# Gated delta-rule phase: the beta/|k|² row scale and how it enters the decay matrices for U and aT

A Trainium2 kernel in Tile, reviewed for correctness before it was run.

## The reference

~~~python
import math, functools
import jax, jax.numpy as jnp
from jax import lax
import numpy as np
D_MODEL = 2048
BATCH = 1
SEQ = 256
DEPTH = 2
CTX_LEN = 256
GRID_W = 64
EPS = 1e-6
SHORT_CONV = 3
A_DK = 128
A_DV = 128
A_HEADS = D_MODEL // 128
A_QK = A_HEADS * A_DK
A_WIDTH = A_HEADS * A_DV
DN_CHUNK = 64
B_WIDTH = D_MODEL
C_WIDTH = D_MODEL
C_GROUPS = D_MODEL // 128
C_CHUNK = 128
D_WIDTH = D_MODEL
D_GROUPS = 4
D_GW = D_WIDTH // D_GROUPS
POOL_RADII = (1, 2, 4, 8)
N_EVEN = (DEPTH + 1) // 2
N_ODD = DEPTH // 2
QKV_W = 2 * A_QK + A_WIDTH
EVEN_SPLITS = (QKV_W, QKV_W + A_WIDTH, QKV_W + A_WIDTH + 4 * A_HEADS,
               QKV_W + A_WIDTH + 4 * A_HEADS + B_WIDTH,
               QKV_W + A_WIDTH + 4 * A_HEADS + 2 * B_WIDTH,
               QKV_W + A_WIDTH + 4 * A_HEADS + 3 * B_WIDTH)
EVEN_COLS = QKV_W + A_WIDTH + 4 * A_HEADS + 4 * B_WIDTH
ODD_SPLITS = (2 * C_WIDTH, 3 * C_WIDTH, 3 * C_WIDTH + D_WIDTH)
ODD_COLS = 3 * C_WIDTH + 2 * D_WIDTH
kernel_name = 'hybrid_deltanet_shortconv_chunkmlp_pool_prefix_dit'
def _rmsnorm(x, w):
    xf = x.astype(jnp.float32)
    y = xf * lax.rsqrt(jnp.mean(xf * xf, axis=-1, keepdims=True) + EPS)
    return (y * w).astype(x.dtype)
def _layernorm(x, w, b):
    xf = x.astype(jnp.float32)
    mu = jnp.mean(xf, axis=-1, keepdims=True)
    xc = xf - mu
    var = jnp.mean(xc * xc, axis=-1, keepdims=True)
    return (xc * lax.rsqrt(var + EPS) * w + b).astype(x.dtype)
def _l2norm(x):
    return x * lax.rsqrt(jnp.sum(x * x, axis=-1, keepdims=True) + EPS)
def _dwconv(t, w):
    K = w.shape[0]
    r = K // 2
    L = t.shape[-2]
    tp = jnp.pad(t, [(0, 0)] * (t.ndim - 2) + [(r, r), (0, 0)])
    out = tp[..., 0:L, :] * w[0]
    for i in range(1, K):
        out = out + tp[..., i:i + L, :] * w[i]
    return out
def _centred_mean(t, r):
    L = t.shape[-2]
    cs = jnp.cumsum(t.astype(jnp.float32), axis=-2)
    cs = jnp.concatenate([jnp.zeros_like(cs[..., :1, :]), cs], axis=-2)
    idx = jnp.arange(L)
    hi = jnp.minimum(idx + r + 1, L)
    lo = jnp.maximum(idx - r, 0)
    s = cs[..., hi, :] - cs[..., lo, :]
    cnt = (hi - lo).astype(jnp.float32)[:, None]
    return (s / cnt).astype(t.dtype)
def _on_rows(fn, t, arg):
    Bn, L, C = t.shape
    rows = L // GRID_W
    return fn(t.reshape(Bn, rows, GRID_W, C), arg).reshape(Bn, L, C)
_conv_latent = functools.partial(_on_rows, _dwconv)
_mean_latent = functools.partial(_on_rows, _centred_mean)
def _gdn_chunk_scan(q, k, v, g, beta, s0):
    Bn, H, L, dk = q.shape
    dv = v.shape[-1]
    C = DN_CHUNK
    n = L // C
    q = q * (dk ** -0.5)
    kb = k * beta[..., None]
    vb = v * beta[..., None]
    rs = lambda t: t.reshape((Bn, H, n, C) + t.shape[3:])
    q, k, kb, vb, g = rs(q), rs(k), rs(kb), rs(vb), rs(g)
    gc = jnp.cumsum(g, axis=-1)
    tril = jnp.tril(jnp.ones((C, C), dtype=bool))
    strict = jnp.tril(jnp.ones((C, C), dtype=bool), -1)
    decay = jnp.exp(jnp.where(tril, gc[..., :, None] - gc[..., None, :], -jnp.inf))
    m = jnp.where(strict, jnp.einsum('bhnid,bhnjd->bhnij', kb, k) * decay, 0.0)
    eye = jnp.eye(C, dtype=jnp.float32)
    t_inv = lax.linalg.triangular_solve(eye + m, jnp.broadcast_to(eye, m.shape),
                                        left_side=True, lower=True, unit_diagonal=True)
    w = jnp.einsum('bhnij,bhnjd->bhnid', t_inv, kb * jnp.exp(gc)[..., None])
    u = jnp.einsum('bhnij,bhnjd->bhnid', t_inv, vb)
    a_intra = jnp.where(tril, jnp.einsum('bhnid,bhnjd->bhnij', q, k) * decay, 0.0)
    qg = q * jnp.exp(gc)[..., None]
    kg = k * jnp.exp(gc[..., -1:] - gc)[..., None]
    g_last = jnp.exp(gc[..., -1])
    def step(S, xs):
        w_i, u_i, a_i, qg_i, kg_i, gl_i = xs
        v_new = u_i - w_i @ S
        o = qg_i @ S + a_i @ v_new
        S = S * gl_i[..., None, None] + jnp.swapaxes(kg_i, -1, -2) @ v_new
        return S, o
    mv = lambda t: jnp.moveaxis(t, 2, 0)
    S, o = lax.scan(step, s0, (mv(w), mv(u), mv(a_intra), mv(qg), mv(kg), mv(g_last)))
    o = jnp.moveaxis(o, 0, 2).reshape(Bn, H, L, dv)
    return o, S
def _even_stream(p, conv, w_conv_qkv, a_log, dt_bias, w_conv_b):
    qkv, z_a, ab, b_g, c_g, h_b, z_b = jnp.split(p, EVEN_SPLITS, axis=-1)
    Bn, L, _ = p.shape
    qkv = jax.nn.silu(conv(qkv, w_conv_qkv))
    q, k, v = jnp.split(qkv, (A_QK, 2 * A_QK), axis=-1)
    heads = lambda t, d: jnp.swapaxes(t.reshape(Bn, L, A_HEADS, d), 1, 2).astype(jnp.float32)
    q = _l2norm(heads(q, A_DK))
    k = _l2norm(heads(k, A_DK))
    v = heads(v, A_DV)
    ab = jnp.transpose(ab.astype(jnp.float32).reshape(Bn, L, 4, A_HEADS), (2, 0, 3, 1))
    a_raw, b_raw = ab[:2], ab[2:]
    g = -jnp.exp(a_log.astype(jnp.float32))[:, None, :, None] * jax.nn.softplus(
        a_raw + dt_bias.astype(jnp.float32)[:, None, :, None])
    beta = jax.nn.sigmoid(b_raw)
    y_b = b_g * conv(c_g * h_b, w_conv_b) * jax.nn.silu(z_b)
    return (q, k, v, g, beta), z_a, y_b
def _even_mixer(h_x, h_c, w_in, w_conv_qkv, a_log, dt_bias, head_norm, w_conv_b, w_out):
    (qx, kx, vx, gx, bx), zx, ybx = _even_stream(h_x @ w_in, _conv_latent, w_conv_qkv, a_log, dt_bias, w_conv_b)
    (qc, kc, vc, gcx, bc), zc, ybc = _even_stream(h_c @ w_in, _dwconv, w_conv_qkv, a_log, dt_bias, w_conv_b)
    Bn = h_x.shape[0]
    o_x = 0.0
    o_c = 0.0
    for d in range(2):
        f = (lambda t: jnp.flip(t, axis=2)) if d == 1 else (lambda t: t)
        s0 = jnp.zeros((Bn, A_HEADS, A_DK, A_DV), jnp.float32)
        oc_d, s_ctx = _gdn_chunk_scan(f(qc), f(kc), f(vc), f(gcx[d]), f(bc[d]), s0)
        ox_d, _ = _gdn_chunk_scan(f(qx), f(kx), f(vx), f(gx[d]), f(bx[d]), s_ctx)
        o_c = o_c + f(oc_d)
        o_x = o_x + f(ox_d)
    def finish(o, z, y_b):
        Bq, H, L, dv = o.shape
        o = _rmsnorm(o, head_norm)
        o = jnp.swapaxes(o, 1, 2).reshape(Bq, L, A_WIDTH).astype(z.dtype) * jax.nn.silu(z)
        return jnp.concatenate([o, y_b], axis=-1) @ w_out
    return finish(o_x, zx, ybx), finish(o_c, zc, ybc)
def _chunk_token_mix(u, v, w_s, b_s):
    Bn, L, _ = v.shape
    n = L // C_CHUNK
    vr = v.reshape(Bn, n, C_CHUNK, C_GROUPS, C_WIDTH // C_GROUPS)
    s = jnp.einsum('gpq,bnqgc->bnpgc', w_s, vr) + b_s.T[:, :, None]
    return u * s.reshape(Bn, L, C_WIDTH)
def _multi_scale_pool(p, mean_fn, pool_w, pool_scale):
    groups = jnp.split(p, D_GROUPS, axis=-1)
    diffs = jnp.stack([mean_fn(gp, r) - gp for gp, r in zip(groups, POOL_RADII)], axis=-2)
    y = jnp.einsum('blgc,gcd->blgd', diffs, pool_w).reshape(p.shape)
    return y * pool_scale
def _odd_stream(p, mean_fn, ln_w, ln_b, w_s, b_s, pool_w, pool_scale, w_out):
    uv, z_c, p_d, z_d = jnp.split(p, ODD_SPLITS, axis=-1)
    u, v = jnp.split(jax.nn.gelu(uv), 2, axis=-1)
    y_c = _chunk_token_mix(u, _layernorm(v, ln_w, ln_b), w_s, b_s) * jax.nn.silu(z_c)
    y_d = _multi_scale_pool(p_d, mean_fn, pool_w, pool_scale) * jax.nn.silu(z_d)
    return jnp.concatenate([y_c, y_d], axis=-1) @ w_out
def setup_inputs(seed: int = 0) -> dict:
    key = jax.random.key(seed)
    ks = jax.random.split(key, 24)
    nrm = lambda k, shape, s: jax.random.normal(k, shape, jnp.float32) * s
    D = D_MODEL
    x = nrm(ks[0], (BATCH, SEQ, D), 1.0)
    c = nrm(ks[1], (BATCH, D), 1.0)
    ctx = nrm(ks[2], (BATCH, CTX_LEN, D), 1.0)
    c_ctx = nrm(ks[3], (D,), 1.0)
    ada_w = nrm(ks[4], (DEPTH, D, 3 * D), 0.5 * D ** -0.5)
    ada_b = nrm(ks[5], (DEPTH, 3 * D), 0.02)
    norm_w = 1.0 + nrm(ks[6], (DEPTH, D), 0.02)
    e_w_in = nrm(ks[7], (N_EVEN, D, EVEN_COLS), D ** -0.5)
    e_conv_qkv = nrm(ks[8], (N_EVEN, SHORT_CONV, QKV_W), SHORT_CONV ** -0.5)
    e_a_log = jnp.log(jax.random.uniform(ks[9], (N_EVEN, 2, A_HEADS), jnp.float32, 1.0, 16.0))
    dt = jnp.exp(jax.random.uniform(ks[10], (N_EVEN, 2, A_HEADS), jnp.float32, math.log(1e-3), math.log(0.1)))
    e_dt_bias = dt + jnp.log(-jnp.expm1(-dt))
    e_head_norm = 1.0 + nrm(ks[11], (N_EVEN, A_DV), 0.02)
    e_conv_b = nrm(ks[12], (N_EVEN, SHORT_CONV, B_WIDTH), SHORT_CONV ** -0.5)
    e_w_out = nrm(ks[13], (N_EVEN, A_WIDTH + B_WIDTH, D), (A_WIDTH + B_WIDTH) ** -0.5)
    o_w_in = nrm(ks[14], (N_ODD, D, ODD_COLS), D ** -0.5)
    o_ln_w = 1.0 + nrm(ks[15], (N_ODD, C_WIDTH), 0.02)
    o_ln_b = nrm(ks[16], (N_ODD, C_WIDTH), 0.02)
    o_w_s = nrm(ks[17], (N_ODD, C_GROUPS, C_CHUNK, C_CHUNK), C_CHUNK ** -0.5)
    o_b_s = nrm(ks[18], (N_ODD, C_GROUPS, C_CHUNK), 0.02)
    o_pool_w = nrm(ks[19], (N_ODD, D_GROUPS, D_GW, D_GW), D_GW ** -0.5)
    o_pool_scale = 1.0 + nrm(ks[20], (N_ODD, D_WIDTH), 0.1)
    o_w_out = nrm(ks[21], (N_ODD, C_WIDTH + D_WIDTH, D), (C_WIDTH + D_WIDTH) ** -0.5)
    final_norm_w = 1.0 + nrm(ks[22], (D,), 0.02)
    return {'x': x, 'c': c, 'ctx': ctx, 'c_ctx': c_ctx, 'ada_w': ada_w, 'ada_b': ada_b, 'norm_w': norm_w,
            'e_w_in': e_w_in, 'e_conv_qkv': e_conv_qkv, 'e_a_log': e_a_log, 'e_dt_bias': e_dt_bias,
            'e_head_norm': e_head_norm, 'e_conv_b': e_conv_b, 'e_w_out': e_w_out,
            'o_w_in': o_w_in, 'o_ln_w': o_ln_w, 'o_ln_b': o_ln_b, 'o_w_s': o_w_s, 'o_b_s': o_b_s,
            'o_pool_w': o_pool_w, 'o_pool_scale': o_pool_scale, 'o_w_out': o_w_out,
            'final_norm_w': final_norm_w}
def reference(x, c, ctx, c_ctx, ada_w, ada_b, norm_w, e_w_in, e_conv_qkv, e_a_log, e_dt_bias, e_head_norm,
              e_conv_b, e_w_out, o_w_in, o_ln_w, o_ln_b, o_w_s, o_b_s, o_pool_w, o_pool_scale, o_w_out,
              final_norm_w):
    for layer in range(DEPTH):
        last = layer == DEPTH - 1
        even = layer % 2 == 0
        i = layer // 2
        need_ctx = even or not last
        mod_x = jax.nn.silu(c) @ ada_w[layer] + ada_b[layer]
        sh_x, sc_x, gt_x = jnp.split(mod_x[:, None, :], 3, axis=-1)
        h_x = _rmsnorm(x, norm_w[layer]) * (1.0 + sc_x) + sh_x
        if need_ctx:
            mod_c = jax.nn.silu(c_ctx) @ ada_w[layer] + ada_b[layer]
            sh_c, sc_c, gt_c = jnp.split(mod_c, 3, axis=-1)
            h_c = _rmsnorm(ctx, norm_w[layer]) * (1.0 + sc_c) + sh_c
        if even:
            y_x, y_c = _even_mixer(h_x, h_c, e_w_in[i], e_conv_qkv[i], e_a_log[i], e_dt_bias[i],
                                   e_head_norm[i], e_conv_b[i], e_w_out[i])
        else:
            odd_args = (o_ln_w[i], o_ln_b[i], o_w_s[i], o_b_s[i], o_pool_w[i], o_pool_scale[i], o_w_out[i])
            y_x = _odd_stream(h_x @ o_w_in[i], _mean_latent, *odd_args)
            if need_ctx:
                y_c = _odd_stream(h_c @ o_w_in[i], _centred_mean, *odd_args)
        x = x + gt_x * y_x
        if not last:
            ctx = ctx + gt_c * y_c
    return _rmsnorm(x, final_norm_w)
_first_inputs = setup_inputs
def setup_inputs(seed=0):
    import zlib
    import numpy as np
    out = dict(_first_inputs(seed))
    spreads = {}
    factors = {'c_ctx': 37.064,
     'norm_w': 5.802,
     'e_head_norm': 64.0,
     'o_ln_w': 64.0,
     'o_ln_b': 64.0,
     'o_b_s': 64.0,
     'o_pool_scale': 23.141,
     'final_norm_w': 8.066,
     'ctx': 8.0,
     'e_a_log': 8.0,
     'e_dt_bias': 8.0}
    for name, (base, spread) in spreads.items():
        noise = np.random.default_rng([zlib.crc32(name.encode()), seed]).standard_normal(out[name].shape)
        drawn = base * np.exp(spread * noise) if base else spread * noise
        out[name] = __import__('jax').numpy.asarray(drawn.astype(out[name].dtype))
    for name, factor in factors.items():
        out[name] = (out[name] * factor).astype(out[name].dtype)
    return out
_narrow_inputs = setup_inputs
def setup_inputs(seed=0):
    out = dict(_narrow_inputs(seed))
    wider = {'e_head_norm': 6.59, 'o_ln_w': 4.39, 'o_ln_b': 4.58, 'o_b_s': 4.49, 'final_norm_w': 3.14}
    for name, times in wider.items():
        mean = out[name].mean()
        out[name] = (mean + times * (out[name] - mean)).astype(out[name].dtype)
    return out
_drawn_inputs = setup_inputs
def setup_inputs(seed=0):
    import zlib
    import numpy as np
    out = dict(_drawn_inputs(seed))
    spreads = {}
    factors = {}
    for name, (base, spread) in spreads.items():
        noise = np.random.default_rng([zlib.crc32(name.encode()), seed]).standard_normal(out[name].shape)
        drawn = base * np.exp(spread * noise) if base else spread * noise
        out[name] = __import__('jax').numpy.asarray(drawn.astype(out[name].dtype))
    for name, factor in factors.items():
        out[name] = (out[name] * factor).astype(out[name].dtype)
    return out
~~~

## The kernel before

This version passed the check below.

Parts that the change does not touch are left out, as marked.

~~~python
from contextlib import ExitStack
import numpy as np
import concourse.bass as bass
import concourse.tile as tile
from concourse import mybir
from concourse._compat import with_exitstack
F32 = mybir.dt.float32
BF16 = mybir.dt.bfloat16
F32R = mybir.dt.float32r
I32 = mybir.dt.int32
AF = mybir.ActivationFunctionType
ALU = mybir.AluOpType
PSUM = bass.MemoryType.PSUM
P = 128
D = 2048
KT = 16
NB = (4, 3, 2)
SLOTS = (3, 2)
HEAD = 3
KV = (0, 1, 2)
EPS = 1e-6
NH = 16
ORDER = ((2, 3, 0, 1), (3, 2, 1, 0))
FCUT = (0, 3, 7, 12, 16)
TAIL = (5, 6)
HP = 1
FINK = 2
RATE = (2.5, 0.6, 1.2, 0.4)
LP = (0.5, 0.5, 0.4, 0.2)
CHUNKS = (1, 2, 4, 4, 5)
RADII = (1, 2, 4, 8)
# ... lines 32 to 107 left out
def body(ctx: ExitStack, tc: tile.TileContext, T, dbg=None):
    nc = tc.nc
    dbg = dbg or {}
    V, S, PE, G = nc.vector, nc.scalar, nc.tensor, nc.gpsimd
    dma = nc.sync.dma_start
    qdma = nc.gpsimd.dma_start
    def pool(name, bufs=1, space=None, stack=ctx, side=None):
# ... lines 115 to 119 left out
        return stack.enter_context(tc.tile_pool(name=name, bufs=bufs, **kw))
# ... lines 121 to 130 left out
    cols = const.tile([P, 371], F32, name="cols")
    dma(cols, T["cols"])
    cst = const.tile([P, 578], F32, name="cst")
# ... lines 134 to 139 left out
    hn5 = const.tile([P, 1], F32, name="hn5")
    V.tensor_scalar(hn5, hnorm, 0.5, None, ALU.mult)
    def sigmoid(dst, e, src):
# ... lines 143 to 145 left out
        S.activation(e, e, AF.Exp)
        V.tensor_tensor(dst, dst, e, ALU.max)
        V.tensor_scalar(e, e, 1.0, None, ALU.add)
        V.reciprocal(e, e)
        V.tensor_tensor(dst, dst, e, ALU.mult)
    cs = const.tile([P, KT, 2], F32, name="cs")
    csf = cs.rearrange("p a b -> p (a b)")
    cse = const.tile([P, 2 * KT], F32, name="cse")
# ... lines 154 to 158 left out
    identr = const.tile([P, P], F32R, name="identr")
    mneg = const.tile([P, 2, P], F32R, name="mneg")
    selr = const.tile([P, 64], F32R, name="selr")
# ... lines 162 to 168 left out
    def wchunk(src, nk, rp=None, hp=None, lp=None, sz=1024, HL=None):
# ... lines 170 to 172 left out
        raw = (rp or wrawp).tile([P, sz], F32, name="raw", tag="raw")
        dma(raw, src)
        H = HL[0] if HL else (hp or whp).tile([P, sz], F32R, name="H", tag="H")
        S.copy(H, raw)
        L = HL[1] if HL else (lp or wlp).tile([P, sz], F32R, name="L", tag="L")
# ... lines 178 to 189 left out
    def proj(src, cols, acts, outs, shared, kts=KT):
        nk = 1024 // cols
        for c in range(kts // nk):
            H, L = wchunk(src[:, c * 1024:(c + 1) * 1024], nk)
# ... lines 194 to 228 left out
    modc = const.tile([P, 64], F32, name="modc")
# ... lines 230 to 232 left out
    def ada_load(u):
        w, col = segs[u // 64][:2]
        k, col = u % KT, col + u // KT % 4 * 512
        araw[u] = adap.tile([P, 512], F32, name="araw", tag="araw", bufs=2)
        dma(araw[u], w[k * P:(k + 1) * P, col:col + 512])
    def ada_acc(u):
        k, raw = u % KT, araw.pop(u)
        if k == 0:
            aacc[u // KT] = adap.tile([P, 512], F32, name="acc", tag="acc", bufs=2)
# ... lines 242 to 244 left out
    def ada_fin(s):
        out0, gate = segs[s // 4][2:]
        t = gp.tile([P, 132], F32, name="adc", tag="g")
        for n in range(4):
            PE.matmul(t[32 * n:32 * n + 32, 0:P], ones[:, 0:32], aacc[s][:, n * P:(n + 1) * P], start=True, stop=True)
        ts = adap.tile([P, P], F32, name="ads", tag="ads")
# ... lines 251 to 255 left out
        if gate is not None and s % 4 == 3:
            t = gp.tile([P, P], F32, name="adr", tag="g")
            PE.transpose(t[0:KT], modc[:, out0:out0 + KT], ident)
            r = adap.tile([KT, P], F32, name="arow", tag="ads")
            S.copy(r, t[0:KT])
            dma(rowd[gate].rearrange("(a b) -> a b", a=KT), r)
    ADA_N = 256 + 1 + FINK
    def ada_step(n=1):
        for _ in range(max(0, min(n, ADA_N - ada_n[0]))):
            u = ada_n[0]
            if u < 256:
# ... lines 267 to 275 left out
    hxH = hxp.tile([P, KT, 256], F32R, name="hxH")
    hxL = hxp.tile([P, KT, 256], F32R, name="hxL")
    eg, ke, egl, beta, ngc, xb = (const.tile([P, 2, 4, NH], F32, name=n)
                                  for n in ("eg", "ke", "egl", "beta", "ngc", "xb"))
    gHL = const.tile([P, 512], F32R, name="gHL")
    nbr2 = const.tile([P, 2, 4, NH], F32, name="nbr2")
    nzs = const.tile([P, 2, 4, NH], F32, name="nzs")
    ksq = const.tile([P, 4, NH], F32, name="ksq")
    kr2 = const.tile([P, 4, NH], F32, name="kr2")
    yo = const.tile([P, 4, 256], F32, name="yo")
    nrs = const.tile([P, 4, NH], F32, name="nrs")
    conv5 = const.tile([P, 48, 3], F32, name="conv5")
    V.tensor_scalar(conv5, convq.rearrange("p (a b) -> p a b", a=48), 0.5, None, ALU.mult)
    convb_v = convb.rearrange("p (a b) -> p a b", a=16)
    def rsqrt(dst, src):
        n = src.free_size()
        t = rsp.tile([P, 16], F32, name="rst", tag="rst")[:, 0:n]
        y = rsp.tile([P, 16], F32, name="rsy", tag="rsy")[:, 0:n]
# ... lines 294 to 314 left out
    def conv_silu(cp, dst, src, w, n):
        t = cp.tile([P, n], F32, name="ct", tag="ct")
        S.activation(t, src, AF.Copy, scale=w[:, 1:2])
        conv_rows(t, src, w, n == 512)
        th = cp.tile([P, n], F32, name="cth", tag="cth")
        S.activation(th, t, AF.Tanh)
        V.scalar_tensor_tensor(dst, th, 1.0, t, ALU.add, ALU.mult)
    with ExitStack() as ph1:
        hcp = pool("hc", stack=ph1)
        hcH = hcp.tile([P, KT, 256], F32R, name="hcH")
        hcL = hcp.tile([P, KT, 256], F32R, name="hcL")
        accp = pool("acc", stack=ph1)
        with ExitStack() as ph0:
            tp = pool("tok", stack=ph0)
            tw = pool("tokw", 2, stack=ph0)
            cs32 = tp.tile([P, KT, 32], F32, name="cs32")
# ... lines 331 to 333 left out
            acc = [accp.tile([P, 2, 512], F32, name="kacc", tag=f"kacc{b}") for b in range(6)]
            def ada_cols(j):
                m = gp.tile([P, 264], F32, name="adm", tag="g")
                for c in range(4):
                    raw = wrawp.tile([P, 1024], F32, name="raw", tag="raw")
# ... lines 339 to 342 left out
                ms = tw.tile([P, 256], F32, name="adms", tag="adms")
# ... lines 344 to 349 left out
            mods = tp.tile([P, 2, KT, 2], F32, name="mods")
            b1 = tp.tile([P, KT], F32, name="b1")
            V.tensor_scalar(b1, adab0[:, KT:2 * KT], 1.0, None, ALU.add)
            toks = []
            def load_consts():
                dma(cst, T["consts"][:, 0:578])
                S.copy(identr, ident)
                t = adap.tile([P, 512], F32, name="mn", tag="araw", bufs=2)[:, 0:256]
# ... lines 358 to 360 left out
            ssq = tp.tile([P, 4], F32, name="ssq")
            rst = tp.tile([P, 4], F32, name="rst")
            def load_tok(s):
                for n in (2 * s, 2 * s + 1):
                    t = tp.tile([P, D], F32, name=f"tok{n}")
                    dma(t, T[("x", "ctx")[s]][n % 2])
                    toks.append(t)
            def norm_tok(s):
                for n in (2 * s, 2 * s + 1):
                    junk = accp.tile([P, 2, 512], F32, name="junk", tag="kacc5")
# ... lines 371 to 378 left out
            def h_cols(j, srcs=(0, 1)):
                tr = gp.tile([P, 4, P], F32, name="trp", tag="g")
                for s in srcs:
# ... lines 382 to 384 left out
                    hf = adap.tile([P, 512], F32, name="hf", tag="araw", bufs=2)[:, 0:256]
# ... lines 386 to 398 left out
            ssh = tp.tile([P, 4, 2], F32, name="ssh")
# ... lines 400 to 408 left out
            for c, n in enumerate(CHUNKS):
                for e in range(2):
                    pp = [pj.tile([P, 2, 512], F32, name="pj", tag="pj") for _ in range(2)]
                    pg = [gp.tile([P, 512], F32, name="pg", tag="g") for _ in range(2)]
# ... lines 413 to 434 left out
        def row(name):
            return ap.tile([64, 512], F32, name=name)
        def ab_proj():
                nonlocal ab
                wab = ap.tile([P, KT, 64], F32, name="wab")
                dma(wab, T["wab"].rearrange("p (k c) -> p k c", k=KT))
                wHL = ap.tile([P, KT, P], F32R, name="wHL")
                split(wHL[:, :, 0:64], wHL[:, :, 64:128], wab)
                abp = gp.tile([P, 512], F32, name="abps", tag="g")
# ... lines 444 to 452 left out
        def ab_rows():
# ... lines 454 to 463 left out
                V.tensor_tensor(q, q, u, ALU.mult)
                for c in (13, 11, 9, 7, 5, 3):
                    V.scalar_tensor_tensor(q, q, 1.0 / c, u, ALU.add, ALU.mult)
                V.scalar_tensor_tensor(q, q, 1.0, y, ALU.add, ALU.mult)
                V.tensor_scalar(a, a, 0.0, None, ALU.max)
                V.scalar_tensor_tensor(q, q, 2.0, a, ALU.mult, ALU.add)
                ea = ap.tile([64, 1], F32, name="ea")
                S.activation(ea, dtc[:, 1:2], AF.Exp)
                g = row("g_")
                V.tensor_scalar(g, q, ea, -1.0, ALU.mult, ALU.mult)
                gc = row("gc")
                g4, c4 = (t.rearrange("p (s b k) -> p s b k", s=8, b=4) for t in (g, gc))
                off = ap.tile([64, 8, 4], F32, name="off")
                D0, D1 = slice(0, 32), slice(32, 64)
                V.tensor_copy(c4[D0, :, :, 0], g4[D0, :, :, 0])
                V.tensor_copy(c4[D1, :, :, 15], g4[D1, :, :, 15])
                for k in range(1, 16):
                    V.tensor_tensor(c4[D0, :, :, k], c4[D0, :, :, k - 1], g4[D0, :, :, k], ALU.add)
                    V.tensor_tensor(c4[D1, :, :, 15 - k], c4[D1, :, :, 16 - k], g4[D1, :, :, 15 - k], ALU.add)
                V.tensor_copy(off[D0, :, 1], c4[D0, :, 0, 15])
                V.tensor_copy(off[D1, :, 2], c4[D1, :, 3, 0])
                for k in (2, 3):
                    V.tensor_tensor(off[D0, :, k], off[D0, :, k - 1], c4[D0, :, k - 1, 15], ALU.add)
                    V.tensor_tensor(off[D1, :, 3 - k], off[D1, :, 4 - k], c4[D1, :, 4 - k, 0], ALU.add)
                V.tensor_tensor(c4[D0, :, 1:4, :], c4[D0, :, 1:4, :],
                                off[D0, :, 1:4].unsqueeze(3).to_broadcast([32, 8, 3, 16]), ALU.add)
                V.tensor_tensor(c4[D1, :, 0:3, :], c4[D1, :, 0:3, :],
                                off[D1, :, 0:3].unsqueeze(3).to_broadcast([32, 8, 3, 16]), ALU.add)
                gl = ap.tile([64, 4, 2], F32, name="gl")
                glf = gl.rearrange("p c s -> p (c s)")
                V.tensor_copy(glf[D0], c4[D0, :, 3, 15])
                V.tensor_copy(glf[D1], c4[D1, :, 0, 0])
                S.copy(gHL[0:64], gc)
                V.tensor_tensor(gHL[64:128], gc, gHL[0:64], ALU.subtract)
                def v4(t):
                    return t.rearrange("p (c s k) -> p c s k", c=4, s=2)
                w, ng, xr, er, kr, lr, br = (row(n) for n in ("w_", "ng", "xr", "er", "kr", "lr", "br"))
                V.tensor_scalar(ng, gc, -1.0, None, ALU.mult)
                V.tensor_tensor(w.rearrange("p (s k) -> p s k", s=8), glf.unsqueeze(2).to_broadcast([64, 8, 64]),
                                gc.rearrange("p (s k) -> p s k", s=8), ALU.subtract)
                V.tensor_copy(xr, ng)
                V.tensor_copy(er, gc)
                V.tensor_copy(kr, w)
                for d, dp in enumerate((D0, D1)):
                    fi, se = d, 1 - d
                    V.tensor_copy(v4(xr)[dp, :, fi, :], v4(w)[dp, :, fi, :])
                    V.tensor_tensor(v4(er)[dp, :, se, :], v4(er)[dp, :, se, :],
                                    gl[dp, :, fi:fi + 1].to_broadcast([32, 4, 64]), ALU.add)
                    V.tensor_tensor(v4(kr)[dp, :, fi, :], v4(kr)[dp, :, fi, :],
                                    gl[dp, :, se:se + 1].to_broadcast([32, 4, 64]), ALU.add)
                V.tensor_tensor(off[:, 0:4, 0:1], gl[:, :, 0:1], gl[:, :, 1:2], ALU.add)
                V.tensor_copy(lr.rearrange("p (c k) -> p c k", c=4), off[:, 0:4, 0:1].to_broadcast([64, 4, P]))
                for t in (er, kr, lr):
                    S.activation(t, t, AF.Exp)
                sigmoid(br, u, ab)
                for src, dst, o in ((er, eg, 0), (kr, ke, 0), (lr, egl, 0), (br, beta, 16), (ng, ngc, 0), (xr, xb, 0)):
                    t = gp.tile([P, 4, 2, 32], F32, name="rt", tag="g")
                    for n in range(4):
                        PE.transpose(t[:, n].rearrange("p a b -> p (a b)"), src[:, n * P:(n + 1) * P], ident[0:64, 0:64])
                    for d in range(2):
                        V.tensor_copy(dst[:, d], t[:, :, d, o:o + NH])
        cp = pool("cv", 2, stack=ph1)
        ab_proj()
        def finish(b, ps):
            grp, kv, half = b // 4, b // 2 % 2, b % 2
            for n in range(2):
                h = grp * 4 + half * 2 + n
                w = conv5[:, 16 + 16 * kv + h, :]
                ft = cp.tile([P, 512], F32, name="kvT", tag="kvT")
                conv_silu(cp, ft, ps[:, n, :], w, 512)
                tr = gp.tile([P, 4, P], F32, name="kvp", tag="g")
                for m in range(4):
                    PE.transpose(tr[:, m, :], ft[:, m * P:(m + 1) * P], ident)
                tk = cp.tile([P, 4, P], F32, name="kvt", tag="kvt")
                if kv == 0:
                    dma(ktd[h], ft)
                    S.copy(tk, tr)
                    jk = cp.tile([P, P], F32, name="jk", tag="jk")
                    for m in range(4):
                        S.activation(jk, tk[:, m, :], AF.Square, accum_out=ksq[:, m, h:h + 1])
                    dma(kkd[h], tk.rearrange("p a b -> p (a b)"))
                else:
                    V.tensor_tensor(tk, tr, nrs[:, :, h:h + 1].to_broadcast([P, 4, P]), ALU.mult)
                    dma(vvd[h], tk.rearrange("p a b -> p (a b)"))
            if b % 4 == 1:
                hs = slice(grp * 4, grp * 4 + 4)
                V.tensor_scalar(kr2[:, :, hs], ksq[:, :, hs], EPS, None, ALU.add)
                rsqrt(nrs[:, :, hs], kr2[:, :, hs])
                V.scalar_tensor_tensor(nrs[:, :, hs], nrs[:, :, hs], -1.0, kr2[:, :, hs], ALU.mult, ALU.mult)
                V.reciprocal(kr2[:, :, hs], kr2[:, :, hs])
        early = [0, 1, 4, 5, 8, 9]
        for step, b in enumerate((12, 13, 2, 3, 6, 7, 10, 11, 14, 15)):
            if step == 3:
                tick[0], tick[2] = RATE[0], 0
            ps = pj.tile([P, 2, 512], F32, name="pj", tag="pj")
            proj(T["wkv"][b // 4, b // 2 % 2, b % 2], 256, [(hxH, hxL), (hcH, hcL)], [ps[:, 0, :], ps[:, 1, :]], 1)
            if early:
                finish(early.pop(0), acc[step])
            finish(b, ps)
            if step == 6:
                ab_rows()
        extra[0] = []
    x1d = tc.dram_tile([2, P, D], F32, name="x1d")
    sq4 = const.tile([P, 2, 4], F32, name="sq4")
    rst1 = const.tile([P, 2], F32, name="rst1")
    rsq1 = const.tile([P, 2], F32, name="rsq1")
    def out_proj(wsrc, act, lay, xt, tmpp, pss, parts, tail, post, slots=()):
        for cb in range(4):
            cs_ = slice(cb * 512, (cb + 1) * 512)
            tl = tail if cb == 3 else 0
            if cb < len(pss):
                ps = [pss[cb][:, 0, :], pss[cb][:, 1, :]]
                projT(wsrc[cb], act, ps, parts[1], begin=False, tail=tl)
            else:
                if cb == 3:
                    ps = [gp.tile([P, 512], F32, name="pg", tag="g") for _ in range(2)]
                else:
                    ps = pj.tile([P, 2, 512], F32, name="pj", tag="pj")
                    ps = [ps[:, 0, :], ps[:, 1, :]]
                projT(wsrc[cb], act, ps, parts[0] + parts[1], tail=tl, slots=slots)
            gt = tmpp.tile([P, 512], F32, name="gts", tag="gts")
            dma(gt, rowd[lay:lay + 1, cs_].partition_broadcast(P))
            if cb == 0:
                for n in range(2):
                    dma(xt[n], (T["x"] if lay == 0 else x1d)[n])
            for n in range(2):
                t = tmpp.tile([P, 512], F32, name="opt", tag="opt")
                V.tensor_tensor(t, ps[n], gt, ALU.mult)
                V.tensor_tensor(xt[n][:, cs_], xt[n][:, cs_], t, ALU.add)
                S.activation(t, xt[n][:, cs_], AF.Square, accum_out=sq4[:, n, cb:cb + 1])
                post(cb, n)
    def load_y(H, L, g0, n, ld=dma):
        for c in range(n):
            t = wrawp.tile([P, 4, 256], F32, name="yld", tag="raw")
            ld(t, ydram[4 * (g0 + c):4 * (g0 + c) + 4].rearrange("k p t -> p k t"))
            c4 = slice(4 * (g0 % 4 + c), 4 * (g0 % 4 + c) + 4)
            split(H[:, c4, :], L[:, c4, :], t)
    tick[0], tick[2] = RATE[1], 1
    y_stack = ExitStack()
    with ExitStack() as ph2:
        A2 = pool("ga2", 2, stack=ph2)
        A = pool("ga", stack=ph2)
        I = pool("gi", stack=ph2)
        B = pool("gb", 2, stack=ph2)
        UT = I.tile([P, 2, 16, 64], F32, name="UT")
        V.memset(UT, 0.0)
        for grp in range(4):
            h0 = grp * 4
            hs = slice(h0, h0 + 4)
            KTt = A.tile([P, 4, 512], F32, name="KTt", tag="KTt")
            Kt = A.tile([P, 4, 4, P], F32, name="Kt", tag="Kt")
            Vn = A.tile([P, 4, 4, P], F32, name="Vn", tag="Vn")
            def kv_load(i):
                t, d = ((KTt, ktd), (Kt.rearrange("p h a b -> p h (a b)"), kkd),
                        (Vn.rearrange("p h a b -> p h (a b)"), vvd))[i]
                qdma(t, d[hs].rearrange("h p t -> p h t"))
            kv_load(0) if KV[0] == 0 else None
            kv_load(1) if KV[1] == 0 else None
            kv_load(2) if KV[2] == 0 else None
            QT = A2.tile([P, 4, 256], F32, name="QT", tag="QT")
            rqs = A2.tile([P, 2, 4], F32, name="rqs", tag="rqs")
            ps = pj.tile([P, 4, 256], F32, name="pj", tag="pj")
            proj(T["wq"][grp], 512, [(hxH, hxL)], [ps[:, n, :] for n in range(4)], 2)
            for i in range(3):
                if KV[i] == 1:
                    kv_load(i)
            for n in range(4):
                conv_silu(B, QT[:, n, :], ps[:, n, :], conv5[:, h0 + n, :], 256)
            qs = [B.tile([P, 2, 256], F32, name="qs", tag="Es") for _ in range(2)]
            for e in range(2):
                S.activation(qs[e], QT[:, 2 * e:2 * e + 2, :], AF.Square)
            rt = gp.tile([P, 264], F32, name="rq", tag="g")
            for n in range(4):
                PE.matmul(rt[32 * n:32 * n + 32, 0:256], ones[:, 0:32], qs[n // 2][:, n % 2, :], start=True, stop=True)
            rs = B.tile([P, 256], F32, name="rs", tag="qs")
            S.copy(rs, rt[:, 0:256])
            rq = rt[:, 256:264].rearrange("p (m n) -> p m n", m=2)
            for m in range(2):
                PE.matmul(rq[:, m, :], rs[:, m * P:(m + 1) * P], sel4, start=True, stop=True)
            qe = A.tile([P, 2, 4], F32, name="qe", tag="qe")
            V.tensor_scalar(qe, rq, EPS, None, ALU.add)
            rsqrt(rqs, qe)
            V.tensor_scalar(rqs, rqs, 128.0 ** -0.5, None, ALU.mult)
            za = A2.tile([P, 4, 256], F32, name="za", tag="za")
            ps = pj.tile([P, 4, 256], F32, name="pj", tag="pj")
            proj(T["wza"][grp], 512, [(hxH, hxL)], [ps[:, n, :] for n in range(4)], 2)
            for i in range(3):
                if KV[i] == 2:
                    kv_load(i)
            S.activation(za, ps, AF.Tanh, scale=0.5)
            V.scalar_tensor_tensor(za, za, 1.0, ps, ALU.add, ALU.mult)
            with (tc.high_priority() if HP else ExitStack()):
                for d in range(2):
                    V.scalar_tensor_tensor(nbr2[:, d, :, hs], beta[:, d, :, hs], -1.0, kr2[:, :, hs], ALU.mult, ALU.mult)
                    V.tensor_tensor(nzs[:, d, :, hs], nbr2[:, d, :, hs], ke[:, d, :, hs], ALU.mult)
                aT = A.tile([P, 2, 2, 4, P], F32, name="aT", tag="aT")
                U = A.tile([P, 2, 4, 4, P], F32, name="U", tag="U")
                for h in range(4):
                    Gm = gp.tile([P, 4, P], F32, name="G", tag="g")
                    for ch in range(4):
                        ct = slice(ch * P, (ch + 1) * P)
                        PE.matmul(Gm[:, ch, :], KTt[:, h, ct], KTt[:, h, ct], start=True, stop=True)
                    Q = gp.tile([P, 2, P], F32, name="Q", tag="g")
                    for ch in range(2):
                        ct = slice(ch * P, (ch + 1) * P)
                        PE.matmul(Q[:, ch, :], KTt[:, h, ct], QT[:, h, ct], start=True, stop=True)
                    for d in range(2):
                        hd = h0 + h
                        E = gp.tile([P, 4, P], F32, name="E", tag="g")
                        r0 = 32 * d + hd
                        PE.matmul(E, selr[:, r0:r0 + 1].to_broadcast([P, P]),
                                  gHL.rearrange("p (c k) -> p c k", c=4), start=True, stop=False)
                        PE.matmul(E, identr, mneg[:, d:d + 1, :].to_broadcast([P, 4, P]), start=False, stop=True)
                        Es = B.tile([P, 4, P], F32, name="Es", tag="Es")
                        fi, se = slice(64 * d, 64 * d + 64), slice(64 - 64 * d, 128 - 64 * d)
                        for ch in range(4):
                            S.activation(Es[:, ch, fi], E[:, ch, fi], AF.Exp, bias=ngc[:, d, ch, hd:hd + 1])
                            S.activation(Es[:, ch, se], E[:, ch, se], AF.Exp, bias=xb[:, d, ch, hd:hd + 1])
                        for ch in range(4):
                            sc = nbr2[:, d, ch, hd:hd + 1]
                            V.scalar_tensor_tensor(U[:, d, ch, h], Gm[:, ch, :], sc, Es[:, ch, :], ALU.mult, ALU.mult)
                            if ch < 2:
                                V.scalar_tensor_tensor(aT[:, d, ch, h], Q[:, ch, :], sc, Es[:, ch, :],
                                                       ALU.mult, ALU.mult)
                Dg = I.tile([P, 32, 32], F32, name="Dg", tag="Dg")
                for d in range(2):
                    for b in range(4):
                        q = 32 * (2 * d + b // 2)
                        src = U[32 * b:32 * b + 32, d, :, :, 32 * b:32 * b + 32].rearrange("p c h i -> p (c h) i")
                        dst = Dg[q:q + 32, :, 16 * (b % 2):16 * (b % 2) + 16].rearrange("p s l -> p l s")
                        if b % 2:
                            S.copy(dst, src)
                        else:
                            V.tensor_copy(dst, src)
                LB = I.tile([P, 32, 32], F32, name="LB", tag="LB")
                V.transpose(LB[0:64], Dg[0:64])
                V.transpose(LB[64:128].rearrange("p a c -> p c a"), Dg[64:128])
                tmp = I.tile([P, 256], F32, name="ltmp", tag="ltmp")
                for m in range(1, 31):
                    n = 31 - m
                    tv = tmp[:, 0:n * m].rearrange("p (a c) -> p a c", a=n)
                    V.tensor_tensor(tv, LB[:, m + 1:, m:m + 1].to_broadcast([P, n, m]),
                                    LB[:, m:m + 1, 0:m].to_broadcast([P, n, m]), ALU.mult)
                    V.tensor_tensor(LB[:, m + 1:, 0:m], LB[:, m + 1:, 0:m], tv, ALU.add)
                V.memset(LB.rearrange("p a c -> p (a c)")[:, 0:1024:33], 1.0)
                DU = I.tile([P, 32, 32], F32, name="DU", tag="Dg")
                DT = I.tile([P, 32, 32], F32, name="DT", tag="DT")
                LBs = LB.rearrange("p a c -> p c a")
                V.transpose(DU[0:64], LB[0:64])
                V.transpose(DU[64:128], LBs[64:128])
                V.transpose(DT[0:64], LBs[0:64])
                V.transpose(DT[64:128], LB[64:128])
                for d in range(2):
                    for b in range(4):
                        q = 32 * (2 * d + b // 2)
                        ls = slice(16 * (b % 2), 16 * (b % 2) + 16)
                        dst = U[32 * b:32 * b + 32, d, :, :, 32 * b:32 * b + 32].rearrange("p c h i -> p (c h) i")
                        S.copy(dst, DU[q:q + 32, :, ls].rearrange("p s l -> p l s"))
                        if b != 3 * (1 - d):
                            c = 32 * (b % 2)
                            V.tensor_copy(UT[32 * b:32 * b + 32, d, :, c:c + 32],
                                          DT[q:q + 32, :, ls].rearrange("p s l -> p l s"))
                Uv = U.rearrange("p d c h i -> p d (c h) i")
                half = ((slice(0, 32), slice(32, 64)), (slice(64, 96), slice(96, 128)))
                quads = [(half[p][d], half[p][1 - d], half[0][d], p, d) for p in range(2) for d in range(2)]
                PT = gp.tile([P, 16, 32], F32, name="PT", tag="g")
                for i in range(16):
                    for a, b, c, p, d in quads:
                        PE.matmul(PT[b, i, :], Uv[a, d, i, b], UT[a, d, i, c], start=True, stop=True)
                PTs = I.tile([P, 16, 32], F32, name="PTs", tag="LB")
                S.copy(PTs[:, 0:8, :], PT[:, 0:8, :])
                V.tensor_copy(PTs[:, 8:16, :], PT[:, 8:16, :])
                XT = gp.tile([P, 16, 32], F32, name="XT", tag="g")
                for i in range(16):
                    for a, b, c, p, d in quads:
                        if p == d:
                            PE.matmul(XT[b, i, :], Uv[b, d, i, b], PTs[b, i, :], start=True, stop=True)
                X = gp.tile([P, 16, 32], F32, name="X", tag="g")
                for i in range(16):
                    for a, b, c, p, d in quads:
                        PE.matmul(X[a, i, :], PTs[b, i, :], Uv[b, d, i, b], start=True, stop=True)
                for a, b, c, p, d in quads:
                    if p == d:
                        S.copy(UT[b, d, :, c], XT[b])
                for a, b, c, p, d in quads:
# ... lines 749 to 753 left out
                PTq = I.tile([P, 16, 64], F32, name="PTq", tag="DT")
                for e in range(2):
                    es = slice(8 * e, 8 * e + 8)
                    t = gp.tile([P, 8, 64], F32, name="P6", tag="g")
# ... lines 758 to 764 left out
                for e in range(2):
                    es = slice(8 * e, 8 * e + 8)
                    t = gp.tile([P, 8, 64], F32, name="X6", tag="g")
# ... lines 768 to 774 left out
                St = A.tile([P, 2, 4, P], F32, name="St", tag="St")
                oacc = [A.tile([P, 4, P], F32, name=f"oacc{c}", tag=f"oacc{c}") for c in range(2)]
                seen = set()
                for s in range(4):
                    for d in range(2):
                        ch = ORDER[d][s]
                        ct = slice(ch * P, (ch + 1) * P)
                        if s > 0:
                            kS = gp.tile([P, 4, P], F32, name="kS", tag="g")
                            for h in range(4):
                                PE.matmul(kS[:, h, :], KTt[:, h, ct], St[:, d, h, :], start=True, stop=True)
                            r = A.tile([P, 4, P], F32, name="r", tag=f"r{d}")
# ... lines 787 to 789 left out
                            if ch < 2:
                                QS = gp.tile([P, 4, P], F32, name="QS", tag="g")
                                for h in range(4):
                                    PE.matmul(QS[:, h, :], QT[:, h, ct], St[:, d, h, :], start=True, stop=True)
                                for h in range(4):
                                    sc = eg[:, d, ch, h0 + h:h0 + h + 1]
                                    if ch not in seen:
                                        S.activation(oacc[ch][:, h, :], QS[:, h, :], AF.Copy, scale=sc)
                                    else:
                                        V.scalar_tensor_tensor(oacc[ch][:, h, :], QS[:, h, :], sc, oacc[ch][:, h, :],
                                                               ALU.mult, ALU.add)
                                seen.add(ch)
                        z = gp.tile([P, 4, P], F32, name="z", tag="g")
# ... lines 803 to 805 left out
                        if s < 3:
                            zk = A.tile([P, 4, P], F32, name="zk", tag=f"zk{d}")
                            for h in range(4):
                                S.activation(zk[:, h, :], z[:, h, :], AF.Copy, scale=nzs[:, d, ch, h0 + h:h0 + h + 1])
                        if ch < 2:
                            zs = A.tile([P, 4, P], F32, name="zs", tag=f"r{d}")
                            S.copy(zs, z)
                        if s < 3:
                            Sp = gp.tile([P, 4, P], F32, name="Sp", tag="g")
# ... lines 815 to 823 left out
                        if ch < 2:
                            az = gp.tile([P, 4, P], F32, name="az", tag="g")
                            for h in range(4):
                                PE.matmul(az[:, h, :], aT[:, d, ch, h, :], zs[:, h, :], start=True, stop=True)
                            V.tensor_tensor(oacc[ch], oacc[ch], az, ALU.add)
                if grp == 0:
                    tap("S", St.rearrange("p d h i -> p (d h i)"))
                ssq = A.tile([P, 2, 4], F32, name="oss", tag="oss")
                fac = A.tile([P, 2, 4], F32, name="fac", tag="fac")
                on = [A.tile([P, 4, P], F32, name="on", tag=f"r{c}") for c in range(2)]
# ... lines 834 to 839 left out
                for c in range(2):
                    V.tensor_tensor(on[c], oacc[c], fac[:, c].unsqueeze(2).to_broadcast([P, 4, P]), ALU.mult)
                    oT = gp.tile([P, 4, P], F32, name="oT", tag="g")
# ... lines 843 to 849 left out
            for j in range(FCUT[grp], FCUT[grp + 1]):
                ps = pj.tile([P, 4, 256], F32, name="pj", tag="pj")
                proj(T["wbb"][j], 512, [(hxH, hxL)], [ps[:, n, :] for n in range(4)], 2)
                cg = B.tile([P, 256], F32, name="cg", tag="ct")
                S.copy(cg, ps[:, 1, :])
                V.tensor_tensor(cg, cg, ps[:, 2, :], ALU.mult)
                t = B.tile([P, 256], F32, name="cbt", tag="cth")
# ... lines 857 to 860 left out
                th = B.tile([P, 256], F32, name="zb", tag="qs")
                S.activation(th, ps[:, 3, :], AF.Tanh, scale=0.5)
                V.scalar_tensor_tensor(th, th, 1.0, ps[:, 3, :], ALU.add, ALU.mult)
                yb = B.tile([P, 256], F32, name="yb", tag="yb")
# ... lines 865 to 868 left out
        ybH = ybp.tile([P, 16, 256], F32R, name="ybH")
        ybL = ybp.tile([P, 16, 256], F32R, name="ybL")
# ... lines 871 to 876 left out
        pss = [pj.tile([P, 2, 512], F32, name="pj", tag="pj") for _ in range(2)]
# ... lines 878 to 883 left out
    yaH = yap.tile([P, 16, 256], F32R, name="yaH")
    yaL = yap.tile([P, 16, 256], F32R, name="yaL")
# ... lines 886 to 896 left out
    hH = H1.tile([P, KT, 256], F32R, name="h1H")
    hL = H1.tile([P, KT, 256], F32R, name="h1L")
    Wo = pool("wo", 2)
    A1 = H1.tile([P, KT], F32, name="A1")
    with ExitStack() as ph3:
# ... lines 902 to 904 left out
        x1 = [x1p.tile([P, D], F32, name=f"x1_{n}") for n in range(2)]
# ... lines 906 to 916 left out
        def h1_rows(n):
            ts = slice(n * P, (n + 1) * P)
            dg = xw.tile([P, P], F32, name="dg", tag="dg")
            V.tensor_scalar(dg, ident, rst1[:, n:n + 1], None, ALU.mult)
            for g in range(4):
                tr = gp.tile([P, 4, P], F32, name="tr1", tag="g")
                hf = xw.tile([P, 4, P], F32, name="hf1", tag="hf1")
                for i in range(4):
                    PE.matmul(tr[:, i, :], x1[n][:, 512 * g + P * i:512 * g + P * (i + 1)], dg, start=True, stop=True)
                for i in range(4):
                    j = 4 * g + i
                    sc, sh = A1[:, j:j + 1], mod1[:, j:j + 1]
                    if i % 2:
                        V.tensor_scalar(hf[:, i, :], tr[:, i, :], sc, sh, ALU.mult, ALU.add)
                    else:
                        S.activation(hf[:, i, :], tr[:, i, :], AF.Identity, scale=sc, bias=sh)
                split(hH[:, 4 * g:4 * g + 4, ts], hL[:, 4 * g:4 * g + 4, ts], hf)
        def hact(k):
            return hH[:, k, :], hL[:, k, :]
        vps = pj.tile([P, 2, 512], F32, name="pj", tag="pj")
# ... lines 937 to 949 left out
    yH = Y1.tile([P, 32, 256], F32R, name="y1H")
    yL = Y1.tile([P, 32, 256], F32R, name="y1L")
    v = [C1.tile([P, D], F32, name=f"v{n}", tag=f"v{n}") for n in range(2)]
    vs = C1.tile([P, 2, 4], F32, name="vs")
    for cb in range(4):
        ps = pj.tile([P, 2, 512], F32, name="pj", tag="pj") if cb else vps
# ... lines 956 to 962 left out
    for g in range(4):
        r = RADII[g]
        ps = pj.tile([P, 4, 256], F32, name="pj", tag="pj")
# ... lines 966 to 968 left out
        W_ = 64 + 2 * r
        for n in range(4):
            pd = Wk.tile([P, 4, W_], F32, name="pd", tag="pd")
# ... lines 972 to 975 left out
            while width * 2 <= 2 * r:
                nw = W_ - 2 * width + 1
                nx = Wk.tile([P, 4, W_], F32, name="pn", tag="pn")
                V.tensor_tensor(nx[:, :, 0:nw], cur[:, :, 0:nw], cur[:, :, width:width + nw], ALU.add)
                cur, width = nx, width * 2
            sm = Wk.tile([P, 4, 64], F32, name="sm", tag="sm")
# ... lines 982 to 985 left out
        ps = pj.tile([P, 4, 256], F32, name="pj", tag="pj")
# ... lines 987 to 989 left out
        ps = pj.tile([P, 4, 256], F32, name="pj", tag="pj")
        proj(T["poolw"][g], 512, [(dH, dL)], [ps[:, n, :] for n in range(4)], 2, kts=4)
        ps5 = Wk.tile([P, 4], F32, name="ps5", tag="ps5")
# ... lines 993 to 996 left out
    nmu = C1.tile([P, 2], F32, name="nmu")
    V.reduce_sum(nmu, vs, mybir.AxisListType.X)
    V.tensor_scalar(nmu, nmu, -1.0 / D, None, ALU.mult)
    vv = C1.tile([P, 2], F32, name="vv")
    vr = C1.tile([P, 2], F32, name="vr")
    vs2 = C1.tile([P, 2, 4], F32, name="vs2")
    for n in range(2):
        for e in range(4):
            es = slice(e * 512, (e + 1) * 512)
            jk = Wo.tile([P, 512], F32, name="vjk", tag="opt")
# ... lines 1007 to 1009 left out
    for e in range(4):
        es = slice(e * 512, (e + 1) * 512)
        lnw = Wk.tile([P, 512], F32, name="lnw", tag="lnw", bufs=1)
        qdma(lnw, T["lnw"][:, es].partition_broadcast(P))
        lnb = Wk.tile([P, 512], F32, name="lnb", tag="lnb", bufs=1)
# ... lines 1015 to 1020 left out
    for blk in range(8):
        ps = pj.tile([P, 4, 256], F32, name="pj", tag="pj")
        proj(T["wuz"][blk], 512, [(hH, hL)], [ps[:, n, :] for n in range(4)], 2)
        wsT = Wk.tile([P, 2, P], F32, name="wsT", tag="wsT")
        qdma(wsT.rearrange("p g q -> p (g q)"), T["wsT"][:, blk * 256:(blk + 1) * 256])
        bsb = Wk.tile([P, 2, P], F32, name="bsb", tag="bsb")
        qdma(bsb.rearrange("p g q -> p (g q)"), T["bs"][:, blk * 256:(blk + 1) * 256].partition_broadcast(P))
        for n in range(2):
            gi = 2 * blk + n
            sp = gp.tile([P, 2, P], F32, name="sp", tag="g")
            for c in range(2):
                PE.matmul(sp[:, c, :], v[c][:, gi * P:(gi + 1) * P], wsT[:, n, :], start=True, stop=True)
            st = Wk.tile([P, 2, P], F32, name="st", tag="st")
            V.tensor_tensor(st, sp, bsb[:, n:n + 1, :].to_broadcast([P, 2, P]), ALU.add)
            st = st.rearrange("p a b -> p (a b)")
            ug = Wk.tile([P, 256], F32, name="ug", tag="ug")
            S.activation(ug, ps[:, n, :], AF.Gelu_apprx_tanh)
            zg = Wk.tile([P, 256], F32, name="zg", tag="zg")
# ... lines 1039 to 1042 left out
    x2 = [C1.tile([P, D], F32, name=f"x2_{n}", tag=f"v{n}") for n in range(2)]
    fws = []
    for e in range(4):
        if e < 2:
            fw = Wk.tile([P, 512], F32, name="fw", tag=("lnw", "lnb")[e], bufs=1)
# ... lines 1048 to 1070 left out
def build(arrays, dbg_shapes=None):
    import concourse.bacc as bacc
    nc = bacc.Bacc("TRN2", target_bir_lowering=False, num_devices=1)
    T = {}
    for name, a in arrays.items():
        T[name] = nc.dram_tensor(f"in_{name}", a.shape, mybir.dt.from_np(a.dtype), kind="ExternalInput").ap()
    T["out"] = nc.dram_tensor("out_0", (2, P, D), F32, kind="ExternalOutput").ap()
    dbg = {}
    for name, s in (dbg_shapes or {}).items():
        dbg[name] = nc.dram_tensor(f"dbg_{name}", s, F32, kind="ExternalOutput").ap()
# ... lines 1081 to 1090 left out
~~~

## The change

The per-row factor beta/(|k|²+eps) is moved out of the VectorE products and into the exponent of the decay matrix. A new `log_scale` step takes its natural log once for all heads, with beta clamped at 1e-30, and adds it to the two bias tables `ngc` and `xb`. The Exp activation on ScalarE then delivers decay and scale together. The six small VectorE instructions per head and direction collapse into two wide ones that multiply by -1.

~~~diff
--- before.py
+++ after.py
@@ -521,8 +521,15 @@
                     for n in range(4):
                         PE.transpose(t[:, n].rearrange("p a b -> p (a b)"), src[:, n * P:(n + 1) * P], ident[0:64, 0:64])
                     for d in range(2):
                         V.tensor_copy(dst[:, d], t[:, :, d, o:o + NH])
+        def log_scale():
+            for d in range(2):
+                V.tensor_scalar(nbr2[:, d], beta[:, d], 1e-30, None, ALU.max)
+                V.tensor_tensor(nbr2[:, d], nbr2[:, d], kr2, ALU.mult)
+            S.activation(nbr2, nbr2, AF.Ln)
+            V.tensor_tensor(ngc, ngc, nbr2, ALU.add)
+            V.tensor_tensor(xb, xb, nbr2, ALU.add)
         cp = pool("cv", 2, stack=ph1)
         ab_proj()
         def finish(b, ps):
             grp, kv, half = b // 4, b // 2 % 2, b % 2
@@ -561,8 +568,9 @@
                 finish(early.pop(0), acc[step])
             finish(b, ps)
             if step == 6:
                 ab_rows()
+                log_scale()
         extra[0] = []
     x1d = tc.dram_tile([2, P, D], F32, name="x1d")
     sq4 = const.tile([P, 2, 4], F32, name="sq4")
     rst1 = const.tile([P, 2], F32, name="rst1")
@@ -678,14 +686,10 @@
                         fi, se = slice(64 * d, 64 * d + 64), slice(64 - 64 * d, 128 - 64 * d)
                         for ch in range(4):
                             S.activation(Es[:, ch, fi], E[:, ch, fi], AF.Exp, bias=ngc[:, d, ch, hd:hd + 1])
                             S.activation(Es[:, ch, se], E[:, ch, se], AF.Exp, bias=xb[:, d, ch, hd:hd + 1])
-                        for ch in range(4):
-                            sc = nbr2[:, d, ch, hd:hd + 1]
-                            V.scalar_tensor_tensor(U[:, d, ch, h], Gm[:, ch, :], sc, Es[:, ch, :], ALU.mult, ALU.mult)
-                            if ch < 2:
-                                V.scalar_tensor_tensor(aT[:, d, ch, h], Q[:, ch, :], sc, Es[:, ch, :],
-                                                       ALU.mult, ALU.mult)
+                        V.scalar_tensor_tensor(U[:, d, :, h], Gm, -1.0, Es, ALU.mult, ALU.mult)
+                        V.scalar_tensor_tensor(aT[:, d, :, h], Q, -1.0, Es[:, 0:2], ALU.mult, ALU.mult)
                 Dg = I.tile([P, 32, 32], F32, name="Dg", tag="Dg")
                 for d in range(2):
                     for b in range(4):
                         q = 32 * (2 * d + b // 2)
~~~

## The check

The check is the build for the chip, then a run in the instruction-level simulator with its race detector on. The run must end, and the outputs must be finite and agree with the reference within bounds. The ways it can end:

A. it passes
B. a data race: two accesses to the same memory (SBUF, PSUM or DRAM) that nothing orders, a PSUM bank conflict among them
C. a semaphore race: a wait that different increments can meet, or an increment or clear that is not ordered with a wait and can change what the wait sees
D. deadlock or hang: instructions wait on each other for ever, whether the build finds the cycle, the simulator stops, or the run times out
E. NaN or inf turns up in an output or on the way
F. wrong values: finite, but they differ from the reference by more than the check allows
G. a read of memory that was never written or still holds another tile's data, or an access out of bounds
H. the build refuses the kernel: no space, an operand or instruction that the hardware rules do not allow, or a check of the builder such as low-precision accumulation
I. the chip stops the program with an error

## The review, before the run

**Order of writes to kr2.** `log_scale` runs at step 6 and reads all of `kr2`. Groups 0, 3, 1 and 2 are filled by `finish(1)`, `finish(13)`, `finish(5)` and `finish(9)`, at steps 1, 1, 3 and 5. All are reciprocated before step 6. Safe.

**nbr2 as scratch.** Its logs are read only inside `log_scale`. Each group rewrites its slice linearly (`beta * -1.0 * kr2`) before `nzs` is formed. Tile orders these accesses. Safe.

**Other readers of ngc and xb.** In the code shown, only the two Exp activations read them. `eg`, `ke` and `egl` come from other rows. Safe.

**Shapes and ports.** `U[:, d, :, h]`, `Gm` and `Es` are [P,4,128]. `aT[:, d, :, h]`, `Q` and `Es[:, 0:2]` are [P,2,128]. Each instruction has one PSUM input. No new tile, slot, bank or hand-written semaphore appears. Safe.

**Log argument.** For context rows, |k|² is about 128·0.5·77² ≈ 4e5, so the smallest argument is about 1e-30·2.6e-6 ≈ 3e-36. That is still a normal fp32 number. The Ln table's accuracy so far down is unproven.

**Numerics of the folded bias (least trusted).** The old code used `exp(gc_i - gc_j)` and multiplied by s = beta·kr2 afterwards. gc_i - gc_j cancels exactly when the two are equal, however large they are. The new bias is fl(-gc_j + ln s), rounded to fp32 in `V.tensor_tensor(ngc, ngc, nbr2, ALU.add)` before the cancellation. The Trainium skill's ScalarE page gives the activation one fused scale-and-bias, which cannot restore bits already lost from the bias.

The size of gc follows from the inputs:
- `e_a_log` is scaled by 8, so `ea` is U^8 with U in 1..16. Its middle value is about 2.7e7 and its top 4e9.
- `c_ctx` ×37 makes the context modulation std about 13. With `norm_w` at 5.8, h_c and its projections have std about 77.
- The scaled dt_bias lies between about -55 and -18. Many context tokens therefore have softplus of tens, and g is near -1e9 in a middle head.
- No clamp appears between `g` and the cumulative sums, so gc reaches 1e9 to 1e12 inside a 64-token chunk.

At 1e9 the fp32 spacing is 64; at 3e10 it is 2048. A typical ln s of -13 vanishes from the sum. For entries with gc_i = gc_j, Es is then 1 instead of about 2.6e-6·beta.

Such entries are common. A token with strongly negative a_raw contributes a g that is absorbed or near zero, so runs of equal gc follow a large step. There U[j,i] becomes about -k_j·k_i. With silu outputs at cosine near 0.3, that is about -1.2e5, where the right value is below 1 in magnitude.

The `LB` elimination then inverts a unit triangular block with off-diagonals of 1e5. Entries grow as (1.2e5)^distance: distance 7 gives 4e35 and distance 8 passes 3.4e38. If about 0.6 of the tokens leave gc unchanged, runs of nine or more occur about once per head and direction over 256 context tokens. There are 32 head-direction pairs. The products with K, V and the state need less growth still.

Once one entry is inf, `LB[m+1:, m] * LB[m, 0:m]` can meet an entry that is zero and give NaN. The matmuls carry it into `St` and then into the latent chunks. The `memset` of the LB diagonal does not help, because these entries are off it.

Latent chunks have smaller gc, but some heads still reach 1e7 or more, and the aT diagonal gets a wrong scale there. Without overflow, the values would therefore be wrong but finite.

The bias itself cannot overflow Exp: ln s is negative, and rounding keeps the sum at or below -gc_j. The inf comes from the inverse. The 1e-30 clamp protects only Ln from zero.

Chances: A 5%, B 1%, C 0%, D 1%, E 71%, F 19%, G 1%, H 2%, I 0%.
Forecast: E.

## The result

The version produced NaN or inf.

~~~text
NonfiniteError: ltmp_6510 has 1 nonfinite elements, 0.0035511363636363635%
~~~

## The repair

A later version passed the same check. Against the failing version:

~~~diff
--- before.py
+++ after.py
@@ -516,25 +516,18 @@
                 for t in (er, kr, lr):
                     S.activation(t, t, AF.Exp)
                 sigmoid(br, u, ab)
                 for src, dst, o in ((er, eg, 0), (kr, ke, 0), (lr, egl, 0), (br, beta, 16), (ng, ngc, 0), (xr, xb, 0)):
                     t = gp.tile([P, 4, 2, 32], F32, name="rt", tag="g")
                     for n in range(4):
                         PE.transpose(t[:, n].rearrange("p a b -> p (a b)"), src[:, n * P:(n + 1) * P], ident[0:64, 0:64])
                     for d in range(2):
                         V.tensor_copy(dst[:, d], t[:, :, d, o:o + NH])
-        def log_scale():
-            for d in range(2):
-                V.tensor_scalar(nbr2[:, d], beta[:, d], 1e-30, None, ALU.max)
-                V.tensor_tensor(nbr2[:, d], nbr2[:, d], kr2, ALU.mult)
-            S.activation(nbr2, nbr2, AF.Ln)
-            V.tensor_tensor(ngc, ngc, nbr2, ALU.add)
-            V.tensor_tensor(xb, xb, nbr2, ALU.add)
         cp = pool("cv", 2, stack=ph1)
         ab_proj()
         def finish(b, ps):
             grp, kv, half = b // 4, b // 2 % 2, b % 2
             for n in range(2):
                 h = grp * 4 + half * 2 + n
                 w = conv5[:, 16 + 16 * kv + h, :]
                 ft = cp.tile([P, 512], F32, name="kvT", tag="kvT")
                 conv_silu(cp, ft, ps[:, n, :], w, 512)
@@ -563,19 +556,18 @@
             if step == 3:
                 tick[0], tick[2] = RATE[0], 0
             ps = pj.tile([P, 2, 512], F32, name="pj", tag="pj")
             proj(T["wkv"][b // 4, b // 2 % 2, b % 2], 256, [(hxH, hxL), (hcH, hcL)], [ps[:, 0, :], ps[:, 1, :]], 1)
             if early:
                 finish(early.pop(0), acc[step])
             finish(b, ps)
             if step == 6:
                 ab_rows()
-                log_scale()
         extra[0] = []
     x1d = tc.dram_tile([2, P, D], F32, name="x1d")
     sq4 = const.tile([P, 2, 4], F32, name="sq4")
     rst1 = const.tile([P, 2], F32, name="rst1")
     rsq1 = const.tile([P, 2], F32, name="rsq1")
     def out_proj(wsrc, act, lay, xt, tmpp, pss, parts, tail, post, slots=()):
         for cb in range(4):
             cs_ = slice(cb * 512, (cb + 1) * 512)
             tl = tail if cb == 3 else 0
@@ -681,20 +673,22 @@
                         r0 = 32 * d + hd
                         PE.matmul(E, selr[:, r0:r0 + 1].to_broadcast([P, P]),
                                   gHL.rearrange("p (c k) -> p c k", c=4), start=True, stop=False)
                         PE.matmul(E, identr, mneg[:, d:d + 1, :].to_broadcast([P, 4, P]), start=False, stop=True)
                         Es = B.tile([P, 4, P], F32, name="Es", tag="Es")
                         fi, se = slice(64 * d, 64 * d + 64), slice(64 - 64 * d, 128 - 64 * d)
                         for ch in range(4):
                             S.activation(Es[:, ch, fi], E[:, ch, fi], AF.Exp, bias=ngc[:, d, ch, hd:hd + 1])
                             S.activation(Es[:, ch, se], E[:, ch, se], AF.Exp, bias=xb[:, d, ch, hd:hd + 1])
-                        V.scalar_tensor_tensor(U[:, d, :, h], Gm, -1.0, Es, ALU.mult, ALU.mult)
-                        V.scalar_tensor_tensor(aT[:, d, :, h], Q, -1.0, Es[:, 0:2], ALU.mult, ALU.mult)
+                        for ch in range(4):
+                            S.activation(Es[:, ch, :], Es[:, ch, :], AF.Copy, scale=nbr2[:, d, ch, hd:hd + 1])
+                        V.tensor_tensor(U[:, d, :, h], Gm, Es, ALU.mult)
+                        V.tensor_tensor(aT[:, d, :, h], Q, Es[:, 0:2], ALU.mult)
                 Dg = I.tile([P, 32, 32], F32, name="Dg", tag="Dg")
                 for d in range(2):
                     for b in range(4):
                         q = 32 * (2 * d + b // 2)
                         src = U[32 * b:32 * b + 32, d, :, :, 32 * b:32 * b + 32].rearrange("p c h i -> p (c h) i")
                         dst = Dg[q:q + 32, :, 16 * (b % 2):16 * (b % 2) + 16].rearrange("p s l -> p l s")
                         if b % 2:
                             S.copy(dst, src)
                         else:
~~~

## Which parts matter

Each of these was run through the same check:

- only the part of the repair at lines 572 to 572 (from `log_scale()`) of the failing version: produced NaN or inf, as before
- only the part of the repair at lines 690 to 691 (from `V.scalar_tensor_tensor(U[:, d, :, h], Gm, -1.0, Es, ALU.mult, ALU.mult`) of the failing version: gave wrong values ("output 0 (1, 256, 2048): relative error 5.881e-01 (under 2e-2 is asked for); farthest at (0, 84, 1650): 20.6357364654541 for -38.386356353759766")
- the repair without its part at lines 525 to 531 (from `def log_scale():`) of the failing version: passed the check
- the repair without its part at lines 690 to 691 (from `V.scalar_tensor_tensor(U[:, d, :, h], Gm, -1.0, Es, ALU.mult, ALU.mult`) of the failing version: produced NaN or inf, as before

## Why

**The fault.** `log_scale` adds ln(beta·kr2) to tables that already hold the cumulative decay: `V.tensor_tensor(ngc, ngc, nbr2, ALU.add)` and the same line for `xb`. Both tables are F32. The Exp activation then forms `E` + bias, which for two tokens of one 64-token chunk is gc_i − gc_j + ln s_j for partition j, with s = beta·kr2. The bias was rounded before gc_i cancelled gc_j.

If ln s is about −13 and |gc_j| is near 1e9, where fp32 spacing is 64, the sum rounds back to −gc_j. At smaller sizes ln s survives only to the nearest fp32 step. Where the logarithm is lost and gc_i equals gc_j, `Es` is 1 instead of s. `V.scalar_tensor_tensor(U[:, d, :, h], Gm, -1.0, Es, ALU.mult, ALU.mult)` adds no scale of its own, so `U` holds bare products −k_j·k_i. The inputs make gc large: `e_a_log` is multiplied by 8 before `S.activation(ea, dtc[:, 1:2], AF.Exp)`.

**How the message arises.** The diagonal 32×32 blocks of `U` pass through `Dg` into `LB`, one block per partition. The elimination writes `tv`, a product of two `LB` entries, into `tmp`, named `ltmp`. One element at 0.0035511363636363635% means 28160 elements, or 128 partitions × 220.

The written size per partition is n·m with n = 31 − m, and 220 comes only from m = 11 or m = 20. So one product in one block overflowed part-way through an elimination. No earlier tile is reported, neither the Ln output nor `Es` nor `U`. This fits finite but unscaled entries that grow at each step.

**What the runs of parts decide.**
- Dropping only the call `log_scale()` leaves no row scale in `U` at all, and the result is again NaN or inf. So an unscaled `U` is enough to overflow.
- Restoring only the linear scale at the two `U`/`aT` lines, with `log_scale()` still called, gives finite but wrong values, relative error 5.881e-01. The linear factor removes the overflow. The error shows that the altered tables still changed the result; entries whose logarithm survived the rounding were scaled twice.
- The repair without the new `U`/`aT` lines is nonfinite, as before.
- The repair that keeps `def log_scale():` uncalled passed, so deleting that definition is tidying only.

**The cure.** Two parts are needed together. Removing the call leaves `ngc` and `xb` as pure decay, so gc_i − gc_j cancels first. The line `S.activation(Es[:, ch, :], Es[:, ch, :], AF.Copy, scale=nbr2[:, d, ch, hd:hd + 1])` then multiplies by the linear factor after the exponential. `nbr2` is already negative, so the −1.0 goes. This cures the arithmetic, and the VectorE products stay wide.

**Not settled.** No run prints gc or the biases, so the rounding loss is inferred from the code and the input factors. Nothing tells m = 11 from m = 20, nor gives the head or group. The accuracy of Ln was not isolated; a version that keeps the logarithm but adds it after the cancellation was not run.

## On a chip

It would do harm on a chip too: the sums are stored in F32 tables, and the Trainium skill's "ScalarE: Activation LUTs" page gives that engine fp32 internal arithmetic, so the lost bits cannot return. The overflow would reach later results as inf or NaN, or as wrong finite numbers. This rests on the code and that page; no chip run is shown.

## The review in hindsight

The review was right in letter and cause. The deciding step compared sizes: "The new bias is fl(-gc_j + ln s), rounded to fp32 in `V.tensor_tensor(ngc, ngc, nbr2, ALU.add)` before the cancellation." It then followed the unscaled entries into the `LB` elimination, the loop that writes the tile the tool named, instead of stopping at wrong values.

Two of its numbers were estimates rather than derivations. "If about 0.6 of the tokens leave gc unchanged" is given without its working, though the dt_bias range and projection spread it lists make it plausible, and the |k|² near 4e5 comes from typical spreads. The forecast of E over F leaned on them, since the same rounding without long runs of equal gc could have been F. The 19% left on F reflects that fairly. The path from inf times zero to NaN and on into `St` was not tested, because the report names only the first overflow in `ltmp`.

## What to carry to other kernels

When a factor is moved into an exponent, work out the fp32 spacing of the term its logarithm is added to, using the real input factors: a spacing well above the logarithm loses the factor, and a smaller one is still an absolute error in the exponent, so a relative error in the result. If the exponent is a difference of large numbers, check what is added to one side before they cancel; the passing version multiplies after the exponential instead. Then ask what the consumer does with an unscaled entry: a triangular inverse can turn a lost scale into overflow rather than a small error.
